# A change to a kernel

A Trainium2 kernel in Tile. Each change is traced through the code before it is run; then its result is given, and at the end why.

## The inputs

From the reference program:

~~~python
D_MODEL = 1024
BATCH = 1
SEQ = 256
DEPTH = 2
CHUNK = 64
EPS = 1e-6
ROPE_BASE = 10000.0
RET_HEADS = 4
RET_DIM = 128
RET_VDIM = 128
ATT_HEADS = 8
ATT_DIM = 64
ATT_LEFT_CHUNKS = 8
REL_CLIP = 128
REL_SIZE = CHUNK - 1 + REL_CLIP + 1
SB_HEADS = 16
SB_DIM = 64
SB_BLOCK = 128
N_EXPERTS = 16
N_GROUPS = 4
TOP_K = 2
D_EXPERT = 512
N_EVEN = (DEPTH + 1) // 2
N_ODD = DEPTH // 2
RET_W = RET_HEADS * RET_DIM
RET_VW = RET_HEADS * RET_VDIM
ATT_W = ATT_HEADS * ATT_DIM
EVEN_IN = 2 * RET_W + 2 * RET_VW + 3 * ATT_W
EVEN_MIX = RET_VW + ATT_W
EVEN_SPLITS = (RET_W, 2 * RET_W, 2 * RET_W + RET_VW, 2 * RET_W + 2 * RET_VW,
               2 * RET_W + 2 * RET_VW + ATT_W, 2 * RET_W + 2 * RET_VW + 2 * ATT_W)
SB_W = SB_HEADS * SB_DIM
ODD_IN = 3 * SB_W
HEAD_DIM = 64
ROPE_DIM = HEAD_DIM // 4
ROPE_THETA = 500000.0
Q_BLOCK = 128
FOX_HEADS = D_MODEL // (2 * HEAD_DIM)
NSA_HEADS = D_MODEL // (2 * HEAD_DIM)
NSA_KV_GROUPS = 2
NSA_HPG = NSA_HEADS // NSA_KV_GROUPS
def setup_inputs(seed=0):
    out = dict(first_inputs(seed))
    for name, value in second_inputs(seed + 1).items():
        if name != "x":
            out[name + "_2"] = value
    return out
def setup_inputs(seed=0):
    import zlib
    import numpy as np
    out = dict(_drawn_inputs(seed))
    spreads = {}
    factors = {'att_q_norm_g': 8.0,
     'att_k_norm_g': 3.837,
     'ev_cmp_pos_k_2': 29.431,
     'ev_cmp_pos_v_2': 4.089,
     'od_lambda_2': 8.0,
     'od_subln_g_2': 64.0,
     'att_rel_bias': 3.241}
    for name, (base, spread) in spreads.items():
        noise = np.random.default_rng([zlib.crc32(name.encode()), seed]).standard_normal(out[name].shape)
        drawn = base * np.exp(spread * noise) if base else spread * noise
        out[name] = __import__('jax').numpy.asarray(drawn.astype(out[name].dtype))
    for name, factor in factors.items():
        out[name] = (out[name] * factor).astype(out[name].dtype)
    return out
~~~

## The kernel

This version passes the check below. Parts that the changes do not touch are left out, as marked.

~~~python
import math
from collections import deque
from contextlib import ExitStack, contextmanager
import numpy as np
import concourse.bass as bass
import concourse.tile as tile
from concourse import mybir
from concourse._compat import with_exitstack
F32 = mybir.dt.float32
F32R = mybir.dt.float32r
BF16 = mybir.dt.bfloat16
I32 = mybir.dt.int32
# ... lines 13 to 17 left out
P = 128
D = 1024
S = 256
KD = 8
# ... lines 22 to 68 left out
        ("before", np.tile(np.concatenate([np.arange(4)[None, :] > np.arange(4)[:, None],
                                           np.arange(4)[None, :] < np.arange(4)[:, None]], axis=1).reshape(1, 32), (P, 1))),
# ... lines 71 to 73 left out
        ("slots", np.tile(np.arange(1, 257), (P, 1))),
# ... lines 75 to 103 left out
class Net:
    def __init__(self, ctx, tc, I, C, ko, fo):
        self.tc, self.nc, self.I, self.C = tc, tc.nc, I, C
# ... lines 107 to 112 left out
        self.sp = en(tc.tile_pool(name="sp", bufs=2))
        self.htp = en(tc.tile_pool(name="ht", bufs=1))
# ... lines 115 to 119 left out
        self.stream, self.split_units, self.raws, self.live, self.hold = deque(), deque(), {}, 0, False
    @contextmanager
    def phase(self, name, ring=0, shared=False):
        tc = self.tc
        with ExitStack() as es:
            private = es.enter_context(tc.tile_pool(name=name, bufs=1, reuse_waits="tile"))
            if ring:
                extra = es.enter_context(tc.tile_pool(name=name + "_ring", bufs=ring, reuse_waits="tile"))
                self.turn = [self.ring] * RING + [extra] * ring + ([self.hl] * HL + [self.htp] if shared else [])
# ... lines 129 to 136 left out
    def bank(self, shape, name="bk", dt=F32):
        t = self.ps.tile([P, 512], dt, tag="bk", name=name)
        n = int(np.prod(shape[1:]))
        v = t[:, :n]
        if len(shape) == 3:
            v = v.rearrange("p (a b) -> p a b", a=shape[1])
        elif len(shape) == 4:
            v = v.rearrange("p (a b c) -> p a b c", a=shape[1], b=shape[2])
        return v[: shape[0]]
# ... lines 146 to 154 left out
    def split(self, src, hi, lo):
        self.nc.scalar.copy(hi, src)
        self.nc.vector.tensor_tensor(lo, src, hi.bitcast(F32), op=ALU.subtract)
    def load(self, src):
        return self.fetch(self.slot([P, src.shape[0] // P, src.shape[1]]), src)
    def slot(self, shape):
        pool = self.turn[self.nload % len(self.turn)]
        self.nload += 1
        return pool.tile(shape, F32, tag="hTlo" if pool is self.htp else "w", name="w")
# ... lines 164 to 188 left out
    def plan_out(self, W, order=None):
# ... lines 190 to 211 left out
        I = self.I
# ... lines 213 to 382 left out
    def hT_tiles(self):
        return (self.htp.tile([P, KD, S], F32R, tag="hThi", name="hThi"),
                self.htp.tile([P, KD, S], F32R, tag="hTlo", name="hTlo"))
# ... lines 386 to 400 left out
    def norm_cols(self, ps, hT, t, k0, A=None, B=None, act=None):
# ... lines 402 to 404 left out
        if A is None:
            self.split(ps, hi, lo)
            return
        f = self.sp.tile([P, 4, P], F32, tag="e1", name="hTf")
# ... lines 409 to 420 left out
        self.split(f, hi, lo)
# ... lines 422 to 453 left out
        nc, I = self.nc, self.I
# ... lines 455 to 474 left out
    def biases(self):
        I = self.I
        v = self.sp.tile([P, P], F32, tag="e2", name="v1")
# ... lines 478 to 485 left out
    def vectors(self):
        nc, I = self.nc, self.I
        o = sum(self.ko["inv2"][::2])
        v2 = self.sp.tile([P, P], F32, tag="e2", name="v2")
        mk = self.sp.tile([P, 3 * P], F32, tag="e2", name="mk")
# ... lines 491 to 522 left out
        nc, I = self.nc, self.I
# ... lines 524 to 560 left out
    def out_start(self, oT, W, ks, parts, order=None):
# ... lines 562 to 598 left out
    def add_gated(self, gate):
        nc = self.nc
        def done(t, ps):
            for c in range(2):
                tmp = self.sp.tile([P, 512], F32, tag="e2", name="gt2")
# ... lines 604 to 607 left out
    def post_norm(self, ps, t, gbc):
# ... lines 609 to 614 left out
        for c in range(2):
            tmp.append(self.sp.tile([P, 512], F32, tag="e2", name="gt2"))
# ... lines 617 to 651 left out
    def p_T(self, ap, p, bufs=2):
# ... lines 653 to 681 left out
    def rel_setup(self):
        nc, I = self.nc, self.I
        hot = self.sp.tile([96, 2, 384], F32, tag="xn", name="hot", bufs=1)
        self.dma(hot, self.C["hot"].rearrange("(a p) u -> p a u", p=96))
        rb = self.sp.tile([8, 192], F32, tag="e2", name="rb")
# ... lines 687 to 700 left out
    def mixer0(self):
        nc, I = self.nc, self.I
        W = I["even_w_in"][0]
        fo = self.fo
        with self.phase("m0") as ap:
# ... lines 706 to 741 left out
            def rotated(dst):
                def evac(t, ps):
                    v = ps.rearrange("p (h two d) -> p h two d", h=4, two=2)
                    t1 = self.sp.tile([P, 4, 2, 64], F32, tag="e1", name="e1")
                    t2 = self.sp.tile([P, 4, 2, 64], F32, tag="e2", name="e2")
# ... lines 747 to 760 left out
            def normed(i, g, scale):
                def evac(t, ps):
                    sq = self.sp.tile([P, 512], F32, tag="e1", name="e1")
# ... lines 764 to 769 left out
                    qn = self.sp.tile([P, 8, 64], F32, tag="e2", name="e2")
# ... lines 771 to 777 left out
                            self.tr(pt[:, m, :], qn[:, 2 * m:2 * m + 2, :].rearrange("p a b -> p (a b)"))
                        nc.scalar.activation(att["qk"][:, i, :, 128 * t:128 * t + 128], pt, AF.Copy, scale=g)
                    self.later(4, turn)
                return evac
            mm = nc.tensor.matmul
            lin, run = self.lin_rows, self.run
            self.along(self.vectors(), 0.3)
            self.along(self.rel_setup(), 0.1)
            self.along(self.ada(12), 0.55)
            run(lin(hT, cols(0), rotated(rqT)))
            run(lin(hT, cols(1), rotated(rkT)))
            run(lin(hT, cols(2), lambda t, ps: self.copy(rv[:, t, :], ps)))
            gates = lin(hT, cols(3), lambda t, ps: nc.scalar.activation(rg[:, t, :], ps, AF.Silu))
            keys = lin(hT, cols(5), normed(1, self.c2[:, 122:123], 1.0))
            self.todo.extend([gates, lin(hT, cols(4), normed(0, self.c2[:, 121:122], 0.125)), keys])
            self.fill(3)
            o = [self.bank([P, 512], name=f"ro{t}") for t in range(2)]
            rp = [None] * 4
            def ret_scores(h):
                ps = self.bank([P, 384], name="rs")
                mm(ps[:, 0:256], rkT[:, h, 0:128], rqT[:, h, :], start=True, stop=True)
                mm(ps[:, 256:384], rkT[:, h, 128:256], rqT[:, h, 128:256], start=True, stop=True)
                rp[h] = ap.tile([P, 384], F32, tag="pT", name="pT", bufs=4)
                nc.vector.tensor_tensor(rp[h], ps, ret[:, h, :], op=ALU.mult)
            def ret_out(h):
                sl = slice(128 * h, 128 * h + 128)
                self.av_rows(o, sl, rp[h], rv, sl)
            self.pipe(4, (ret_scores, ret_out), 1)
            self.need(gates)
            for t in range(2):
                sq = self.sp.tile([P, 512], F32, tag="e1", name="e1")
                nc.scalar.activation(sq, o[t], AF.Square)
                ss = self.sp.tile([P, 4], F32, tag="ss4", name="ss4")
                nc.vector.tensor_reduce(ss, sq.rearrange("p (h d) -> p h d", h=4), axis=AX.X, op=ALU.add)
                r = self.rstd(ss, 128, "rstd4")
                g = self.sp.tile([P, 4, 128], F32, tag="e2", name="e2")
                nc.gpsimd.tensor_tensor(g, rg[:, t, :].rearrange("p (h d) -> p h d", h=4),
                                        r.unsqueeze(2).to_broadcast([P, 4, 128]), op=ALU.mult)
                oo = ap.tile([P, 512], F32, tag="oo", name="oo", bufs=2)
                nc.vector.tensor_tensor(oo, o[t], g.rearrange("p h d -> p (h d)"), op=ALU.mult)
                self.later(4, lambda t=t, oo=oo: self.rows_T(oo, oT, 0, 4, t))
                self.fill(1)
            hank = ap.tile([P, 8, 256], F32, tag="rqk", name="hank")
            nc.gpsimd.dma_start(hank, bass.AP(tensor=self.rel.tensor, offset=self.rel.offset,
                                              ap=[[1, P], [384, 8], [1, 256]]))
            self.need(keys)
            av = ap.tile([P, 2, 512], F32, tag="rv", name="av")
            values = lin(hT, cols(6), lambda t, ps: self.copy(av[:, t, :], ps))
            self.todo.extend([values, self.out_start(oT, I["even_w_out"][0], 6, [(0, 0), (0, 1), (1, 0)])])
            at = [None] * 8
            anti = ap.tile([P, P], F32R, name="anti")
            nc.vector.tensor_copy(anti, f("anti"))
            def scores(h):
                b = 64 * (h % 2)
                hk = ap.tile([P, 2, 256], F32R, tag="oo", name="hk", bufs=2)
                self.split(hank[:, h, :], hk[:, 0, :], hk[:, 1, :])
                def more(ps):
                    for i in range(2):
                        mm(ps[:, 0:128], anti, hk[:, i, 128:256], start=False, stop=False)
                        mm(ps[:, 128:384], anti, hk[:, i, :], start=False, stop=False)
                at[h] = self.weights_rows(ap, att["qk"][b:b + 64, 0, h // 2, :], att["qk"][b:b + 64, 1, h // 2, :], more, "chunk")
            def turned(h):
                at[h] = self.p_T(ap, at[h], 4)
            def out(h):
                if h % 2 == 0:
                    return
                self.need(values)
                o = self.bank([P, S], name="ao")
                self.both(o, at[h - 1:h + 1], [av[:, :, 64 * (h - 1 + b):64 * (h + b)] for b in range(2)])
                self.finish(oT, o, 4 + h // 2)
                self.ready = 5 + h // 2
            self.fill(2)
            self.pipe(8, (scores, turned, out), 0.9)
            self.drain()
            self.settle()
            self.out_end(self.add_gated(self.gate[0, 2]))
    def moe(self, l):
        nc, I, tc = self.nc, self.I, self.tc
        V = nc.vector
        mm = nc.tensor.matmul
# ... lines 858 to 863 stand in the diff
            gate = self.gate[l, 5]
            slots = self.k("slots")
            rwa = self.sp.tile([P, KD, NE], F32, tag="gt", name="rwa")
            rwp = mp.tile([P, KD, 2, NE], F32R, name="rwp")
            V.tensor_tensor(rwa, self.rw, A.unsqueeze(2).to_broadcast([P, KD, NE]), op=ALU.mult)
            self.split(rwa, rwp[:, :, 0, :], rwp[:, :, 1, :])
            rwb = self.sp.tile([P, KD, NE], F32, tag="gt", name="rwb")
            V.tensor_tensor(rwb, self.rw, B.unsqueeze(2).to_broadcast([P, KD, NE]), op=ALU.mult)
            fold = mp.tile([2 * NE, NE], F32, name="fold")
            eye = self.k("ident")[0:2 * NE, :]
            V.tensor_tensor(fold, eye[:, 0:NE], eye[:, NE:2 * NE], op=ALU.add)
            rb = mp.tile([P, NE], F32, name="rb")
            V.tensor_reduce(rb, rwb.rearrange("p k e -> p e k"), axis=AX.X, op=ALU.add)
            pb = self.bank([P, NE], name="rb")
            mm(pb, self.k("ones"), rb, start=True, stop=True)
            V.tensor_copy(rb, pb)
            xn = self.sp.tile([P, 2, D], F32, tag="xn", name="xn", bufs=1)
            hi, lo = hT = self.hT_tiles()
            sc = mp.tile([P, 2, 16], F32, name="sc")
            xh = mp.tile([P, 2, D], F32R, name="xh")
            xl = mp.tile([P, 2, D], F32R, name="xl")
            lg, rs = {}, {}
            def logits(t):
                ps = self.bank([2 * NE, P], name="rl")
                for k in range(KD):
                    for i in range(2):
                        mm(ps, rwp[:, k, :, :].rearrange("p a e -> p (a e)"), hT[i][:, k, 128 * t:128 * t + 128],
                           start=k + i == 0, stop=k + i == KD)
                lg[t] = self.sp.tile([2 * NE, P], F32, tag="gt", name="lg")
                nc.scalar.copy(lg[t], ps)
            def scored(t):
                pl = self.bank([P, NE], name="rlT")
                mm(pl, lg[t], fold, start=True, stop=True)
                V.scalar_tensor_tensor(sc[:, t, :], pl, rs[t], rb, op0=ALU.mult, op1=ALU.add)
                nc.scalar.activation(sc[:, t, :], sc[:, t, :], AF.Sigmoid)
            def parts(t):
                for c in range(2):
                    sl = (slice(None), t, slice(512 * c, 512 * c + 512))
                    pin(nc.scalar.copy(xh[sl], xn[sl]))
                    pin(nc.gpsimd.tensor_tensor(xl[sl], xn[sl], xh[sl].bitcast(F32), op=ALU.subtract))
            for t in range(2):
                for k0 in (0, 4):
                    self.norm_cols(self.norm_turn(self.x, t, k0), hT, t, k0)
                rs[t] = self.norm_rows(self.x, t, xn, t)
            for t in range(2):
                logits(t)
            parts(0)
            for t in range(2):
                scored(t)
            parts(1)
            sel = mp.tile([P, 2, 16], F32, name="sel")
            V.tensor_tensor(sel, sc, rbias.unsqueeze(1).to_broadcast([P, 2, 16]), op=ALU.add)
            def rank(val, n, nm):
                c = self.sp.tile([P, n, 4, 8], F32, tag="gt", name=nm + "c")
                own = val.unsqueeze(3).to_broadcast([P, n, 4, 4])
                other = val.unsqueeze(2).to_broadcast([P, n, 4, 4])
                V.tensor_tensor(c[:, :, :, 0:4], other, own, op=ALU.is_gt)
                V.tensor_tensor(c[:, :, :, 4:8], other, own, op=ALU.is_ge)
                m = self.k("before").rearrange("p (a b) -> p a b", a=4).unsqueeze(1).to_broadcast([P, n, 4, 8])
                V.tensor_tensor(c, c, m, op=ALU.mult)
                r = mp.tile([P, n, 4], F32, name=nm + "r")
                V.tensor_reduce(r, c, axis=AX.X, op=ALU.add)
                return r
            sel4 = sel.rearrange("p t (g e) -> p (t g) e", e=4)
            pair = mp.tile([P, 8, 6], F32, name="pair")
            V.tensor_tensor(pair[:, :, 0:3], sel4[:, :, 0:3], sel4[:, :, 1:4], op=ALU.add)
            V.tensor_tensor(pair[:, :, 3:5], sel4[:, :, 0:2], sel4[:, :, 2:4], op=ALU.add)
            V.tensor_tensor(pair[:, :, 5:6], sel4[:, :, 0:1], sel4[:, :, 3:4], op=ALU.add)
            gs = mp.tile([P, 2, 4], F32, name="gs")
            V.tensor_reduce(gs.rearrange("p t g -> p (t g)"), pair, axis=AX.X, op=ALU.max)
            re = rank(sel4, 8, "e")
            rg = rank(gs, 2, "g")
            V.tensor_scalar(re, re, 1.5, None, op0=ALU.is_lt)
            pick = mp.tile([P, 2, 16], BF16, name="pick")
            V.scalar_tensor_tensor(pick.rearrange("p t (g e) -> p (t g) e", e=4),
                                   rg.rearrange("p t g -> p (t g)").unsqueeze(2).to_broadcast([P, 8, 4]), 0.5, re,
                                   op0=ALU.is_lt, op1=ALU.mult)
            pr = self.bank([P, 2, 16], name="pr")
            ones = self.b16["ones"]
            mm(pr[:, 0, :], self.b16["lexc"], pick[:, 0, :], start=True, stop=True)
            mm(pr[:, 1, :], ones, pick[:, 0, :], start=True, stop=False)
            mm(pr[:, 1, :], self.b16["lexc"], pick[:, 1, :], start=False, stop=True)
            rk = mp.tile([P, 2, 16], F32, name="rk")
            V.scalar_tensor_tensor(rk, pr, 1.0, pick, op0=ALU.add, op1=ALU.mult)
            pc = self.bank([1, 16], name="pc")
            mm(pc, ones[:, 0:1], pick[:, 0, :], start=True, stop=False)
            mm(pc, ones[:, 0:1], pick[:, 1, :], start=False, stop=True)
            cnt = mp.tile([1, 8], F32, name="cnt")
            V.tensor_reduce(cnt, pc.rearrange("p (a b) -> p a b", b=2), axis=AX.X, op=ALU.max)
            for p in range(FIRST):
                V.tensor_tensor(cnt[:, 7:8], cnt[:, p:p + 1], cnt[:, 7:8], op=ALU.max)
            cnti = mp.tile([1, 8], I32, name="cnti")
            V.tensor_copy(cnti, cnt)
            cs = mp.tile([P, 2, 16], F32, name="cs")
            V.tensor_tensor(cs, sc, pick, op=ALU.mult)
            den = mp.tile([P, 2], F32, name="den")
            V.tensor_reduce(den, cs, axis=AX.X, op=ALU.add)
            V.reciprocal(den, den)
            V.tensor_tensor(cs, cs, den.unsqueeze(2).to_broadcast([P, 2, 16]), op=ALU.mult)
            ch = mp.tile([P, 2, 16], F32R, name="ch")
            cl = mp.tile([P, 2, 16], F32R, name="cl")
            self.split(cs, ch, cl)
            def hot(ps, c0, n):
                m, ohs = 2 * len(ps), []
                io = slots[:, c0:c0 + n].unsqueeze(1).to_broadcast([P, m, n])
                for t in range(2):
                    oh = mp.tile([P, m, n], F32R, tag=f"oh{m}{t}", name="oh")
                    e = rk[:, t, 2 * ps[0]:2 * ps[0] + m].unsqueeze(2).to_broadcast([P, m, n])
                    V.tensor_tensor(oh, e, io, op=ALU.is_equal)
                    ohs.append(oh.rearrange("p e s -> p (e s)"))
                return ohs
            def gather(oh, hg, k0=0, k1=KD):
                n = hg.shape[2]
                per = min(512 // n, 4)
                for b0 in range(k0, k1, per):
                    ph = self.bank([P, per, n], name="ph")
                    for b in range(per):
                        for i, (t, xx) in enumerate(((0, xh), (0, xl), (1, xh), (1, xl))):
                            pin(mm(ph[:, b, :], xx[:, t, 128 * (b0 + b):128 * (b0 + b) + 128], oh[t],
                                   start=i == 0, stop=i == 3))
                    for b in range(per):
                        k = b0 + b
                        nc.scalar.activation(hg[:, k, :], ph[:, b, :], AF.Identity,
                                             scale=A[:, k:k + 1], bias=B[:, k:k + 1])
            def places(oh, p, r, keep=True):
                pS = self.bank([P, 256], name="pS")
                pw = self.bank([P, 16], name="pw")
                for t in range(2):
                    self.tr(pS[:, 128 * t:128 * t + 128], oh[t].bitcast(F32))
                    mm(pw, oh[t], ch[:, t, :], start=t == 0, stop=False)
                    mm(pw, oh[t], cl[:, t, :], start=False, stop=t == 1)
                if keep:
                    Sm = mp.tile([P, 256], F32R, tag="Sm", name="Sm", bufs=3)
                    ws = mp.tile([P, 1], F32, tag="ws", name="ws", bufs=3)
                else:
                    Sm = self.sp.tile([P, 256], F32R, tag="e1", name="Sma")
                    ws = mp.tile([P, 1], F32, tag="wsa", name="wsa")
                nc.scalar.copy(Sm, pS)
                m = 32 if r else 64
                for i in range(P // m):
                    e = 2 * p + i % 2
                    nc.scalar.copy(ws[m * i:m * i + m, :], pw[m * i:m * i + m, e:e + 1])
                return Sm, ws
            def up(p, W):
                new = p % 2 == 0
                if new:
                    hg = self.sp.tile([P, KD, 256], F32, tag="xn", name="hg", bufs=1)
                    self.first = hot((p, p + 1), 0, 64), hg
                    gather(*self.first, 0, 6)
                oh, hg = self.first
                q = slice(128 * (p % 2), 128 * (p % 2) + 128)
                pg = self.bank([P, 512], name="pg")
                pu = self.bank([P, 512], name="pu")
                for w, pp in ((W[0], pg), (W[1], pu)):
                    for k in range(KD):
                        if new and w is W[0] and k == 4:
                            gather(oh, hg, 6, 8)
# ... lines 1021 to 1026 stand in the diff
                V.tensor_tensor(hd, hd, pu, op=ALU.mult)
                pt = self.bank([P, 4, P], name="hT")
                for k in range(4):
                    self.tr(pt[:, k, :], hd[:, 128 * k:128 * k + 128])
                hidT = self.sp.tile([P, 4, P], F32, tag="e2", name="hidT")
                V.tensor_copy(hidT, pt)
                return hidT, Sm, ws
            def scatter(py, t, c, Sm, eh, el):
                mm(py, Sm, eh, start=True, stop=False)
                mm(py, Sm, el, start=False, stop=True)
                xs = self.x[:, t, 512 * c:512 * c + 512]
                V.tensor_tensor(xs, xs, py, op=ALU.add)
            def down(W, hidT, Sm, ws, last=False):
                eo = self.htp.tile([P, 4, 512], F32R, tag="hThi", name="eo")
                po = [self.bank([P, 512], name="po") for c in range(2)]
                for k0 in (0, 2):
                    for c in range(2):
                        for k in range(k0, k0 + 2):
                            for j in range(2):
                                pin(mm(po[c][64 * j:64 * j + 64, :], hidT[:, k, 64 * j:64 * j + 64],
                                       W[2][j][k // 2][:, k % 2, 512 * c:512 * c + 512], start=k == 0, stop=k == 3,
                                       tile_position=(0, 64 * j)))
                for c in range(2):
                    cs = slice(512 * c, 512 * c + 512)
                    of = self.sp.tile([P, 512], F32, tag="gt", name="of")
                    V.scalar_tensor_tensor(of, po[c], ws, gate[:, cs], op0=ALU.mult, op1=ALU.mult)
# ... lines 1053 to 1064 stand in the diff
                gather(oh, hg)
                pp = self.bank([P, 512], name="pgu")
                for gu in ((0, 1),) if W else ((0,), (1,)):
                    w = W[:2] if W else [weights(src, 512, p, self.spare) if c in gu else None
                                         for c, src in enumerate(("exp_w_gate", "exp_w_up"))]
                    for k in range(KD):
                        for c in gu:
                            for j in range(2):
                                i = 2 * c + j
                                mm(pp[32 * i:32 * i + 32, :], hg[:, k, 32 * j:32 * j + 32], w[c][j][k // 4][:, k % 4, :],
                                   start=k == 0, stop=k == KD - 1, tile_position=(0, 32 * i))
                twice = self.sp.tile([P, 2, 2, 64], F32R, tag="gt", name="ohd")
                for t in range(2):
                    V.tensor_copy(twice[:, t], oh[t].unsqueeze(1).to_broadcast([P, 2, 64]))
                Sm, ws = places([twice[:, t].rearrange("p c s -> p (c s)") for t in range(2)], p, r, keep)
                hd = self.sp.tile([P, 512], F32, tag="gt", name="hda")
                nc.scalar.copy(hd, pp)
                pt = self.bank([P, 4, P], name="hT")
                for k in range(4):
                    self.tr(pt[:, k, :], hd[:, 128 * k:128 * k + 128])
# ... lines 1085 to 1091 stand in the diff
                    for i in range(4):
                        j, c = i % 2, i // 2
                        mm(po[32 * i:32 * i + 32, :], hidT[:, k, 32 * j:32 * j + 32],
                           w[j][k // 2][:, k % 2, 512 * c:512 * c + 512], start=k == 0, stop=k == 3,
                           tile_position=(0, 32 * i))
                of = self.sp.tile([P, 512], F32, tag="gt", name="of")
                for c in range(2):
# ... lines 1099 to 1110 stand in the diff
                        if p == 7 and r == 1:
                            self.spare = [self.slot([P, 2048]) for i in range(4)]
                        for pp, w in [(p, W)] + [(e, None) for e in range(FIRST if p == 7 else 0)]:
                            hidT = self.sp.tile([P, 4, 64], F32, tag="gt", name="hidTa")
                            Sm, ws = more_up(pp, r, w, hidT, False)
                            more_down(pp, w, hidT, Sm, ws)
                        rounds(p, r + 1, W)
            engines = (mybir.EngineType.PE, mybir.EngineType.DVE, mybir.EngineType.Activation)
            def weights(src, step, p, into=None):
                w = I[src][l, 2 * p], I[src][l, 2 * p + 1]
                n = w[0].shape[1]
                into = [t.rearrange("p (k n) -> p k n", n=n) for t in into or [self.slot([P, 2048]) for i in range(4)]]
                cut = [(j, k0) for k0 in range(0, w[0].shape[0], step) for j in range(2)]
                t = [self.fetch(raw, w[j][k0:k0 + step, :]) for raw, (j, k0) in zip(into, cut)]
                return t[0::2], t[1::2]
            for p in range(8):
                W = [weights("exp_w_gate", 512, p), weights("exp_w_up", 512, p), weights("exp_w_down", 256, p)]
                if p >= FIRST:
                    count = nc.values_load(cnti[0:1, p:p + 1], min_val=0, max_val=S,
                                           engines=engines + (mybir.EngineType.SP,) * (p == 7))
                own = up(p, W)
                if p < FIRST:
                    down(W, *own)
                elif p < 7:
                    hidT = self.sp.tile([P, 4, 64], F32, tag="e2", name="hidTb")
                    with tc.If(count > 64):
                        Sm, ws = more_up(p, 1, W, hidT, True)
# ... lines 1138 to 1144 stand in the diff
                    self.resume()
                    down(W, *own, True)
    def mixer1(self):
        nc, I = self.nc, self.I
        W = I["odd_w_in"][0]
        V, Sc = nc.vector, nc.scalar
        mm = nc.tensor.matmul
        with self.phase("m1") as ap:
            oT = ap.tile([P, KD, S], F32R, name="oTh"), ap.tile([P, KD, S], F32R, name="oTl")
            hT = self.norm_T(self.x, *self.scale_shift(1, 0))
            part = {}
            nuinc = ap.tile([P, P], F32R, name="nuinc")
            nones = ap.tile([P, P], F32R, name="nones")
            V.tensor_copy(nuinc, self.k("nuinc"))
            V.tensor_copy(nones, self.k("nones"))
            def dense(g):
                qT = ap.tile([P, 2, S], F32, tag="qT", name="qT", bufs=2)
                kT = ap.tile([P, 2, S], F32, tag="kT", name="kT", bufs=2)
                v = ap.tile([P, 2, 256], F32, tag="v", name="v", bufs=2)
                part[g] = qT, kT, v
                yield from self.lin_rows(hT, W[:, 2048 + 256 * g:2304 + 256 * g], lambda t, ps: self.copy(v[:, t, :], ps))
                yield from self.lin_cols(hT, W[:, 256 * g:256 * g + 256],
                                         lambda b, ps: Sc.activation(qT[:, b, :], ps, AF.Copy, scale=0.125))
                yield from self.lin_cols(hT, W[:, 1024 + 256 * g:1280 + 256 * g], lambda b, ps: self.copy(kT[:, b, :], ps))
            st = {}
            def scores(i):
                if i % 4 == 0:
                    self.drain()
                    if i < 12:
                        self.todo.append(dense(i // 4 + 1))
                    else:
                        self.todo.append(self.out_start(oT, I["odd_w_out"][0], 6, [(0, 0), (0, 1), (1, 0)]))
                b, m = 64 * (i % 2), i % 4 // 2
                qT, kT, _ = part[i // 4]
                q, k = qT[b:b + 64, m, :], kT[b:b + 64, m, :]
                z = self.bank([P, 384], name="z")
                mm(z[:, 0:256], k[:, 0:128], q, start=True, stop=False)
                mm(z[:, 256:384], k[:, 128:256], q[:, 128:256], start=False, stop=False)
                self.add_mask(z, "stick")
                u = ap.tile([P, 384], F32, tag="u", name="u", bufs=4)
                V.tensor_scalar(u, z, 60.0, None, op0=ALU.min)
                Sc.activation(u, u, AF.Exp)
                Sc.activation(u, u, AF.Ln, bias=1.0)
                V.tensor_tensor(u, u, z, op=ALU.max)
                uh = ap.tile([P, 384], F32R, tag="uh", name="uh", bufs=3)
                ul = ap.tile([P, 384], F32R, tag="ul", name="ul", bufs=3)
                self.split(u, uh, ul)
                st[i] = z, uh, ul
            def sums(i):
                z, *us = st[i]
                for u in us:
                    mm(z[:, 0:256], nuinc, u[:, 0:256], start=False, stop=False, skip_group_check=True)
                    mm(z[:, 128:256], nones, u[:, 256:384], start=False, stop=False, skip_group_check=True)
                    mm(z[:, 256:384], nuinc, u[:, 256:384], start=False, stop=u is us[1], skip_group_check=True)
                a = ap.tile([P, 384], F32, tag="a", name="a", bufs=3)
                Sc.activation(a, z, AF.Exp)
                st[i] = a
            def out(i):
                b, a = 64 * (i % 2), st[i]
                if i % 2 == 0:
                    st["o"] = self.bank([P, 256], name="so")
                o, v = st["o"], part[i // 4][2]
                vs = slice(64 * (i % 4), 64 * (i % 4) + 64)
                mm(o[b:b + 64, :], v[:, 0, vs], a[:, 0:256], start=True, stop=False, tile_position=(0, b))
                mm(o[b:b + 64, 128:256], v[:, 1, vs], a[:, 256:384], start=False, stop=True, tile_position=(0, b))
                if i % 2:
                    Sc.copy(oT[0][:, i // 2, :], o)
                    V.tensor_tensor(oT[1][:, i // 2, :], o, oT[0][:, i // 2, :].bitcast(F32), op=ALU.subtract)
                    self.ready = i // 2 + 1
            self.along(self.ada(8), ADA1)
            self.run(dense(0))
            self.flush()
            self.pipe(16, (scores, sums, out), 1)
            self.drain()
            self.settle()
            self.out_end(self.add_gated(self.gate[1, 2]))
    def rope_setup(self):
        nc = self.nc
        V = nc.vector
        with self.tc.tile_pool(name="rp", bufs=1) as rp:
# ... lines 1225 to 1254 left out
    def rope_rows(self, view, t, nh):
# ... lines 1256 to 1258 left out
        a = self.sp.tile([P, 4, nh, 8], F32, tag="e2", name="rope")
# ... lines 1260 to 1265 left out
    def mixer2(self):
        nc, I = self.nc, self.I
        V, Sc, G = nc.vector, nc.scalar, nc.gpsimd
        mm = nc.tensor.matmul
        W = I["ev_w_in_2"][0]
        with self.phase("m2") as ap:
# ... lines 1272 to 1350 left out
            def compressed():
# ... lines 1352 to 1359 left out
                for i, (nm, c0) in enumerate((("k", 520), ("v", 648))):
# ... lines 1361 to 1366 left out
                    Y[nm] = self.sp.tile([P, 16, 2, 16], F32, tag="e1", name="Y")
# ... lines 1368 to 1379 left out
                for nm in "kv":
# ... lines 1381 to 1386 left out
                    part.append(self.sp.tile([P, P], F32, tag="e2", name="cpart"))
# ... lines 1388 to 1410 left out
                rep = self.sp.tile([P, 2, 4, 16], F32, tag="e2", name="rep")
# ... lines 1412 to 1505 left out
    def mixer3(self):
        nc, I = self.nc, self.I
        V, Sc, G = nc.vector, nc.scalar, nc.gpsimd
        mm = nc.tensor.matmul
        W = I["od_w_in_2"][0]
        lam_init = 0.8 - 0.6 * math.exp(-0.3 * 1)
        with self.phase("m3") as ap:
# ... lines 1513 to 1527 left out
            def dense(g):
# ... lines 1529 to 1532 left out
                def rotated(dst, sc):
                    def evac(t, ps):
                        rows = self.sp.tile([P, 256], F32, tag="e1", name="e1")
# ... lines 1536 to 1610 left out
    def cross(self, l):
        nc, I = self.nc, self.I
        V, Sc = nc.vector, nc.scalar
        mm = nc.tensor.matmul
        with self.phase(f"ca{l}") as ap:
# ... lines 1616 to 1654 left out
            for t in range(2):
                oo = self.sp.tile([P, 512], F32, tag="e1", name="e1")
# ... lines 1657 to 1662 left out
    def ffn(self, l):
        nc, I = self.nc, self.I
        V, Sc = nc.vector, nc.scalar
        mm = nc.tensor.matmul
        with self.phase(f"ff{l}", 2) as ap:
# ... lines 1668 to 1672 left out
            def up(f):
# ... lines 1674 to 1684 left out
                self.split(g, gh, gl)
# ... lines 1686 to 1710 left out
def tile_net(ctx, tc, I, C, ko, fo, out, stages=None):
    nc = tc.nc
    net = Net(ctx, tc, I, C, ko, fo)
    on = lambda s: stages is None or s in stages
# ... lines 1715 to 1759 left out
    arrays, I = {}, {}
# ... lines 1761 to 1763 left out
        I[name] = nc.dram_tensor(f"in_{name}", a.shape, mybir.dt.from_np(a.dtype), kind="ExternalInput").ap()
# ... lines 1765 to 1774 left out
~~~

## The check

Each version is built for the chip and then run in the instruction-level simulator with its race detector on. The run must end, and the outputs must be finite and agree with the reference within bounds. A version can fail by a data race, a semaphore race, a deadlock, NaN or inf, wrong values, a read of memory that it has not written, or a refusal by the build. The simulator fills memory that was never written with NaN and refuses most reads of bytes that still belong to an earlier tile. Tile gives a tile its slot at its first write; tiles of one tag take their slots in the order in which the code first writes them, while other ready work may be reordered; a deadlock over slots is found when the kernel is built. The race detector takes semaphore waits and drains, with what follows from them, as order. Queue order serves between TensorE's matmuls and transposes, except in the row-tile case below; on another engine it does not order a compute instruction's write after an earlier compute instruction's read, whatever the distance. It also counts as data races, when nothing orders them, two engines on one PSUM bank and 32-partition quadrant, reads included; two matmuls from different row tiles of one tiling mode into one bank and quadrant; and two Pool instructions in which different Q7 cores both read or both write the same 16 partitions, the cores being counted from each operand's start partition. A wait on an engine's compute instruction covers its earlier compute instructions. Most reads of SBUF or PSUM bytes last written under another tensor's name are refused, padding included.

## Change 1, to the kernel above

~~~diff
--- before.py
+++ after.py
@@ -858,6 +858,7 @@
         A, B = self.scale_shift(l, 1)
         with self.phase(f"moe{l}", MOE_RING, True) as mp:
             self.table("sigmoid_and_others")
+            self.pending = None
             self.hold = False
             pin = tc.keep_in_program_order
             rbias = self.rbias
@@ -1021,6 +1022,8 @@
                         for j in range(2):
                             pin(mm(pp[64 * j:64 * j + 64, :], hg[:, k, q][:, 64 * j:64 * j + 64], w[j][k // 4][:, k % 4, :],
                                    start=k == 0, stop=k == KD - 1, tile_position=(0, 64 * j)))
+                if self.pending:
+                    self.pending()
                 Sm, ws = places([oh[t][:, q] for t in range(2)], p, 0)
                 hd = self.sp.tile([P, 512], F32, tag="e1", name="hd")
                 nc.scalar.activation(hd, pg, AF.Silu)
@@ -1053,12 +1056,15 @@
                     self.split(of, eo[:, c, :], eo[:, 2 + c, :])
                     if last and c == 0:
                         self.table("natural_log_exp_and_others")
+                def back():
+                    for c in range(2):
+                        for t in range(2):
+                            scatter(self.bank([P, 512], name="py"), t, c, Sm[:, 128 * t:128 * t + 128],
+                                    eo[:, c, :], eo[:, 2 + c, :])
+                self.pending = back
                 if last:
                     self.split_ahead(PRE)
-                for c in range(2):
-                    for t in range(2):
-                        scatter(self.bank([P, 512], name="py"), t, c, Sm[:, 128 * t:128 * t + 128],
-                                eo[:, c, :], eo[:, 2 + c, :])
+                    back()
             def more_up(p, r, W, hidT, keep):
                 oh = hot((p,), 32 + 32 * r, 32)
                 hg = self.sp.tile([P, KD, 64], F32, tag="e1", name="hga")
@@ -1085,7 +1091,7 @@
                 nc.scalar.activation(hidT, pt[:, :, 0:64], AF.Silu)
                 V.tensor_tensor(hidT, hidT, pt[:, :, 64:128], op=ALU.mult)
                 return Sm, ws
-            def more_down(p, W, hidT, Sm, ws):
+            def more_down(p, W, hidT, Sm, ws, own=False):
                 po = self.bank([P, 512], name="po")
                 w = W[2] if W else weights("exp_w_down", 256, p, self.spare)
                 for k in range(4):
@@ -1099,12 +1105,16 @@
                     h = slice(64 * c, 64 * c + 64)
                     V.scalar_tensor_tensor(of[h, :], po[h, :], ws[h, :], gate[h, 512 * c:512 * c + 512], op0=ALU.mult,
                                            op1=ALU.mult)
-                eo = self.htp.tile([P, 4, 512], F32R, tag="hThi", name="eo")
-                self.split(of, eo[:, 0, :], eo[:, 1, :])
+                if own:
+                    eh, el = (self.sp.tile([P, 512], F32R, tag="e1", name="eoa") for i in range(2))
+                else:
+                    eo = self.htp.tile([P, 4, 512], F32R, tag="hThi", name="eo")
+                    eh, el = eo[:, 0, :], eo[:, 1, :]
+                self.split(of, eh, el)
                 for c in range(2):
                     h = slice(64 * c, 64 * c + 64)
                     for t in range(2):
-                        scatter(self.bank([P, 512], name="py"), t, c, Sm[h, 128 * t:128 * t + 128], eo[h, 0, :], eo[h, 1, :])
+                        scatter(self.bank([P, 512], name="py"), t, c, Sm[h, 128 * t:128 * t + 128], eh[h, :], el[h, :])
             def rounds(p, r, W):
                 if r < 7:
                     with tc.If(count > 32 + 32 * r):
@@ -1138,7 +1148,7 @@
                         rounds(p, 2, W)
                     down(W, *own)
                     with tc.If(count > 64):
-                        more_down(p, W, hidT, Sm, ws)
+                        more_down(p, W, hidT, Sm, ws, True)
                 else:
                     rounds(p, 1, W)
                     self.turn, self.nload = [self.ring] * RING, 0
~~~

### Trace

1. Hunks in order.
 (a) `self.pending = None` at the start of each MoE phase.
 (b) In `up`, after the gate and up matmuls and before `places`: `if self.pending: self.pending()`.
 (c) `down` wraps its four scatters in `back`, stores it in `self.pending`, and calls it at once only if `last`, after `split_ahead(PRE)`. It touches `eo` (pool `htp`, tag `hThi`, one buffer), `Sm` (tag `Sm`, bufs=3), the py banks (tag `bk`) and `self.x`.
 (d) `more_down` gains `own`. When it is true, the split goes to two [P,512] F32R tiles of `sp` tag `e1` instead of `hThi`.
 (e) The scatter operands become `eh[h, :]` and `el[h, :]`.
 (f) The call after `down` for FIRST <= p < 7 passes `True`.

2. Is every `back` run exactly once? For p=0, `up(0)` sees None; `down(0)` stores back0. `up(1)` emits its gate/up matmuls, calls back0, then `down(1)` overwrites pending. A middle trip, p=4: `up(4)` runs back3, and `down(4)` stores back4. For p=7, `up(7)` runs back6; `down(W, *own, True)` stores back7 and calls it. The call in `up` stands at body indentation, outside the `for w` and `for k` loops, so it fires once per `up`. All eight contributions reach `self.x`. The stale back7 is dropped by `self.pending = None` in the next phase, before its first `up`. The `up` in `ffn` is another local function.

3. Does the closure bind the right tiles? `back` reads `Sm` and `eo`, both locals of that `down` call, so each call has its own cell. Its `c` and `t` are its own loop variables. Nothing in `down` reassigns `Sm` or `eo` afterwards. The arguments equal the old ones: `Sm[:, 128t:128t+128]`, `eo[:, c, :]`, `eo[:, 2 + c, :]`.

4. Can `hThi` deadlock, with one buffer and `eo` now living from `down(p)` into `up(p+1)`? Writers of `hThi` between those points would have to wait on a release that follows them in the code. After `down(p)` comes `more_down(..., True)`, which takes `e1` and not `hThi`. Then come the weights of p+1, whose `slot` uses tag `hTlo` of `htp`, not `hThi`. Then `values_load`, then `up(p+1)` with back(p). The nested rounds, `rounds(p, 2, W)` and `rounds(7, 1, W)`, use `own=False` and so take `hThi`, but they stand after `up(p)`, where back(p-1) has been emitted, and before `down(p)` writes its own `eo`. The FIRST pairs redone at p=7 sit in the same place. The branch `if own:` is what keeps the one risky user off the slot.

5. Are the two `e1` slots free in the second If? Earlier `e1` users for pair p: `hd` of `up(p)`, last read by its four transposes, and inside the first If `hga` and possibly `Sma`, all with last reads inside that If. `places` with keep=True puts `Sm` in `mp`, so `more_down(True)` holds no `e1` operand from `more_up`. `eh` and `el` then take both slots; `of` and its `ws` are elsewhere. Both tiles are last read by scatters in the same If, and the next `e1` write is `hd` of `up(p+1)`. That chain needs only earlier instructions. Size: 512*4 = 2048 bytes, equal to `hd` in the same tag, so no growth.

6. Are the new operands legal and written? The generator unpacks into exactly two tiles. `split` writes all 128 partitions and 512 columns of `eh` by ScalarE copy and of `el` by a VectorE subtract reading `eh` through bitcast. `of` is filled in both halves, h = 0:64 and 64:128. The matmuls take `Sm[h, ...]` and `eh[h, :]` with the same start partition, 0 or 64, K=64. Shapes are [64,128] and [64,512], one 2 KiB bank out.

7. Row tiles: c=0 uses rows 0-63 and c=1 rows 64-127. Does any pair share a bank while in flight? Each scatter has its own `self.bank`, and a slot changes hands only after the VectorE add that reads py, so the second matmul follows the first through that read. `back` uses K=128.

8. PSUM: at the new point pg and pu are live, then four py, pS, pw and pt come. In code order that is 2 live plus py x4, pS, pw, more than eight once ph is counted. Could pw need pg's bank in strict rotation? Slots come from a free pool: in `mixer0` the two `o` banks stay live through a four-head pipeline taking its own banks, so released slots are what later tiles get. Each py is released by an add that needs only Sm, `eo` and x, all from earlier code. pg waits on nothing that waits on pw except code order. The number of `bk` buffers is in left-out lines, but even four would allow progress here, with pS and pw the next live pair.

9. Pinned order: can `pin` make a cycle? Pinned matmuls of `up(p+1)` come before the unpinned scatter(p), which are followed by pinned `down(p+1)` matmuls. Scatter(p) needs `eo(p)`, produced from po(p), whose pinned matmuls are earlier still. `eo(p+1)` waits for scatter(p), also earlier. No back edge appears.

10. `Sm` lifetime: Sm(p) and the kept one from the first If are two of three. back(p) is emitted before `places` of p+1, so the peak does not rise above two at a new write. `ws` is not read by `back`. The `oh` tiles are rewritten by `hot` at even p, and `back` does not read them.

11. Values and order on `self.x`: the additional If scatter for p now precedes back(p). Both are read-modify-writes by VectorE on the same tile, and a sum in another order changes only rounding. Tile tracks each access. x is not read elsewhere in the expert loop: gathers read xh and xl. The next phase reads x after back7.

12. Conditional blocks: `eo(p)` and Sm(p) cross the If on count > 64; they are written before it and read after it, with no access inside. Inside are only PE, VectorE and ScalarE instructions, the engines for which `count` was loaded. `values_load` for p+1 precedes back(p), but `back` uses no register.

13. `self.pending` as a name: the other uses of such an attribute in `Net`, if any, would be in left-out lines; the printed lines show none.

14. Weighing: no race, slot cycle or lost contribution was found. The riskiest new access is the late read of `eo` and `Sm` in `up(p+1)`; it is closed by `if own:` taking `e1`, and by the call to `self.pending()` before `places`. What remains is the unseen PSUM buffer count and the hidden name. The forecast is that the version passes.

Verdict before the run: it passes the check (chance of passing: 88 in 100).

### Result

The version passed the check.

## Why change 1 passed

A near version deadlocked:

~~~text
DeadlockException: Deadlock detected!
Tile eoa_3165 (needed by I-3167, InstTensorTensor from kernel.py::157) is waiting for a slot of tag 'e2' of pool 'sp' (bufs=2); all of that tag's slots are held by eoa_3164, hidTb_2267.
If the tiles on a line above must be live at the same time, raise bufs= for their tag or give some of them another tag.
  line 1781, in kernel: with tile.TileContext(nc, schedule_with_timeline_sim=True) as tc:
~~~

From that version to this one:

~~~diff
--- before.py
+++ after.py
@@ -1107,5 +1107,5 @@
                                            op1=ALU.mult)
                 if own:
-                    eh, el = (self.sp.tile([P, 512], F32R, tag="e2", name="eoa") for i in range(2))
+                    eh, el = (self.sp.tile([P, 512], F32R, tag="e1", name="eoa") for i in range(2))
                 else:
                     eo = self.htp.tile([P, 4, 512], F32R, tag="hThi", name="eo")
~~~

The easiest place to break is `more_down(p, W, hidT, Sm, ws, True)` in the second `with tc.If(count > 64):`. Its split needs two tiles at once, because `lo` is computed from `hi.bitcast(F32)`, and the `sp` tags `e1` and `e2` have two slots each.

The near version differs only in the tag: `eh, el` came from `e2`. `hidT = self.sp.tile([P, 4, 64], F32, tag="e2", name="hidTb")` is made before the first If and read by the po matmuls inside the second. The message names `eoa_3164` and `hidTb_2267` as holders while the second `eoa_3165` waits. That hidTb still holds its slot after its last reading matmul is likely because its release stands outside the If, which is scheduled as a unit; the message does not say so.

With `tag="e1"` no outside tile is held: `hd` is last read by the transposes in `up`, `hga` inside the first If, and the kept `Sm` is in `mp`. Both slots are free. Using `e1` also keeps this branch off the single `hThi` buffer, whose `eo` from `down` now waits for `back` in the next `up`.

On a chip. No chip run of this version is shown, and a pass in the simulator leaves that open.

The trace in hindsight. Step 5 decided it: it asked whether both `e1` slots are free in the second If and listed their earlier users. Step 4 gave the other half, that `if own:` keeps the extra split off `hThi` while `eo` is pending. The trace did not mention that `hidTb` sits in `e2`, so it did not show why the choice of `e1` matters.

Step 8 rested on the left-out number of `bk` buffers, and step 13 on left-out uses of `pending`; the pass settles both for this build. The 2048 bytes of step 5 and the eight contributions of step 2 recount correctly.

To carry over. When a consumer is deferred and a conditional helper is moved to another tag, count the slots of that tag at the helper's writes, including any tile written outside the If and read inside it as still held. A split into two tiles of one tag needs two slots free together.
